# A change to a kernel

A Trainium2 kernel in Tile. Each change is traced through the code before it is run; then its result is given, and at the end why.

## The inputs

From the reference program:

~~~python
D_MODEL = 1024
BATCH = 1
SEQ = 2048
DEPTH = 2
DEC_BATCH = 8
DEC_SEQ = 8
PAST_LEN = 4096
PAGE_SIZE = 128
N_A = DEPTH // 2
N_B = DEPTH - N_A
D_RNN = D_MODEL
N_RNN_BLOCKS = 8
RNN_BLOCK = D_RNN // N_RNN_BLOCKS
CONV_W = 4
RGLRU_C = 8.0
N_HEADS = 16
HEAD_DIM = D_MODEL // N_HEADS
D_ATTN = N_HEADS * HEAD_DIM
Q_BLOCK = 128
EPS = 1e-6
kernel_name = "hawk_fox_yoco_step"
_drawn_inputs = setup_inputs
def setup_inputs(seed: int = 0) -> dict:
    key = jax.random.key(seed)
    ks = list(jax.random.split(key, 32))
    f32 = jnp.float32
    n_pages = PAST_LEN // PAGE_SIZE
    n_used = DEC_BATCH * n_pages
    n_pool = n_used + n_used // 4
    nrm = lambda k, s, sc: jax.random.normal(k, s, f32) * sc
    x_prompt = nrm(ks[0], (BATCH, SEQ, D_MODEL), 1.0)
    x_sample = nrm(ks[1], (DEC_BATCH, DEC_SEQ, D_MODEL), 1.0)
    b_f = jax.random.uniform(ks[2], (N_HEADS,), f32, 1.0, 6.0)
    cache_k = nrm(ks[3], (n_pool, PAGE_SIZE, N_HEADS, HEAD_DIM), 1.0)
    cache_v = nrm(ks[4], (n_pool, PAGE_SIZE, N_HEADS, HEAD_DIM), 1.0)
    cache_logf = jax.nn.log_sigmoid(nrm(ks[5], (n_pool, PAGE_SIZE, N_HEADS), 1.0) + b_f)
    state_rnn = nrm(ks[6], (N_A, DEC_BATCH, D_RNN), 0.5)
    state_conv = nrm(ks[7], (N_A, DEC_BATCH, CONV_W - 1, D_RNN), 1.0)
    page_table = jax.random.permutation(ks[8], n_pool)[:n_used].reshape(DEC_BATCH, n_pages).astype(jnp.int32)
    p_lam = jax.random.uniform(ks[9], (N_A, D_RNN), f32, 0.9, 0.999)
    return {
        "x_prompt": x_prompt,
        "x_sample": x_sample,
        "cache_k": cache_k,
        "cache_v": cache_v,
        "cache_logf": cache_logf,
        "state_rnn": state_rnn,
        "state_conv": state_conv,
        "page_table": page_table,
        "a_pre_norm": 1.0 + nrm(ks[10], (N_A, D_MODEL), 0.05),
        "a_post_norm": 1.0 + nrm(ks[11], (N_A, D_MODEL), 0.05),
        "a_w_in": nrm(ks[12], (N_A, D_MODEL, 2 * D_RNN), D_MODEL ** -0.5),
        "a_conv_w": nrm(ks[13], (N_A, CONV_W, D_RNN), CONV_W ** -0.5),
        "a_conv_b": nrm(ks[14], (N_A, D_RNN), 0.02),
        "a_w_ga": nrm(ks[15], (N_A, N_RNN_BLOCKS, RNN_BLOCK, RNN_BLOCK), RNN_BLOCK ** -0.5),
        "a_b_ga": nrm(ks[16], (N_A, D_RNN), 0.1),
        "a_w_gx": nrm(ks[17], (N_A, N_RNN_BLOCKS, RNN_BLOCK, RNN_BLOCK), RNN_BLOCK ** -0.5),
        "a_b_gx": nrm(ks[18], (N_A, D_RNN), 0.1),
        "a_lambda": jnp.log(p_lam) - jnp.log1p(-p_lam),
        "a_w_out": nrm(ks[19], (N_A, D_RNN, D_MODEL), D_RNN ** -0.5),
        "kv_norm": 1.0 + nrm(ks[20], (D_MODEL,), 0.05),
        "w_kv": nrm(ks[21], (D_MODEL, 2 * D_ATTN + N_HEADS), D_MODEL ** -0.5),
        "b_f": b_f,
        "b_pre_norm": 1.0 + nrm(ks[22], (N_B, D_MODEL), 0.05),
        "b_post_norm": 1.0 + nrm(ks[23], (N_B, D_MODEL), 0.05),
        "b_w_in": nrm(ks[24], (N_B, D_MODEL, 2 * D_ATTN), D_MODEL ** -0.5),
        "b_w_out": nrm(ks[25], (N_B, D_ATTN, D_MODEL), D_ATTN ** -0.5),
    }
def setup_inputs(seed=0):
    import zlib
    import numpy as np
    out = dict(_drawn_inputs(seed))
    spreads = {}
    factors = {}
    for name, (base, spread) in spreads.items():
        noise = np.random.default_rng([zlib.crc32(name.encode()), seed]).standard_normal(out[name].shape)
        drawn = base * np.exp(spread * noise) if base else spread * noise
        out[name] = __import__('jax').numpy.asarray(drawn.astype(out[name].dtype))
    for name, factor in factors.items():
        out[name] = (out[name] * factor).astype(out[name].dtype)
    return out
~~~

## The kernel

This version passes the check below. Parts that the changes do not touch are left out, as marked.

~~~python
from contextlib import ExitStack
from functools import partial
from itertools import islice
import concourse.bass as bass
import concourse.tile as tile
from concourse import mybir
from concourse.bass import ds
from concourse.masks import make_identity
from concourse._compat import with_exitstack
F32 = mybir.dt.float32
F32R = mybir.dt.float32r
I32 = mybir.dt.int32
# ... lines 13 to 17 left out
P = 128
D = 1024
KB = 8
SEQ = 2048
DB = 8
DS = 8
NSAMP = DB * DS
H = 16
HD = 64
# ... lines 27 to 29 left out
WC = 256 + H
EPS = 1e-6
RSQRT_MAGIC = 1597463007.0
CHUNKS_A = (1024, 1024)
A0_BUFS = 4
CHUNKS_B = (1024, 512, 512)
B_ORDER = [("k", 0)] + [("q", c) for c in range(4)] + [("k", 1), ("v", 0), ("v", 1), ("k", 2), ("k", 3), ("v", 2), ("v", 3)]
B_ORDER += [("g", c) for c in range(4)]
B_ENDS = B_ORDER[:9] + B_ORDER[12:] + B_ORDER[9:12]
SHARE = 1.13
SPAN = 0.9
LEAD = 18
RAMP = 8
NS = 3
SHARE0 = 2.0
LEFT = 16
# ... lines 46 to 52 stand in the diff
AFT = 14
class Turns:
    def __init__(self, nc, pattern):
        table = {"V": nc.vector, "G": nc.gpsimd, "A": nc.scalar}
        self.engines = [table[c] for c in pattern]
        self.i = 0
    def __call__(self):
        e = self.engines[self.i % len(self.engines)]
        self.i += 1
        return e
SYNC = mybir.DependencyInfo(mybir.DependencyClass.Sync, mybir.DependencyReason.DATA)
ORDER = mybir.DependencyInfo(mybir.DependencyClass.NoSync, mybir.DependencyReason.DATA)
def f(ap):
    return ap.bitcast(F32)
@with_exitstack
def tile_hawk_fox(
    ctx: ExitStack,
# ... lines 70 to 74 left out
):
    nc = tc.nc
    V, A, G, T, S = nc.vector, nc.scalar, nc.gpsimd, nc.tensor, nc.sync
    def cp(eng, out, in_):
        if eng is A:
            A.copy(out, in_)
        elif eng is G:
            G.tensor_scalar(out, in_, 1.0, 0.0, op0=ALU.mult, op1=ALU.add)
        else:
            V.tensor_copy(out, in_)
    def tt(eng, out, a, b, op):
        eng.tensor_tensor(out, a, b, op=op)
# ... lines 87 to 90 left out
    def paged():
        return tc.issue_after(place["S"]) if "S" in place else ExitStack()
    def together(mms, after=(), beside=False):
        first = mms[0]().ins
        for d in after:
            tc.add_manual_dep(first, d.ins.name, SYNC)
        if beside:
            behind("T", first)
        with tc.high_priority(), tc.issue_after(first):
            for mm in mms[1:]:
                mm()
# ... lines 102 to 111 left out
    class SC:
        def __init__(self, i, t0, n, width):
# ... lines 114 to 120 left out
            self.groups = [(lo, hi - lo) for lo, hi in zip(edges, edges[1:])]
            self.mh = max(w for _, w in self.groups)
# ... lines 123 to 131 left out
    for s in sca:
        s.oh, s.ol = ({c0: dt_(f"o{x}{s.i}_{c0}", [D, C]) for c0, C in s.groups} for x in "hl")
    xh_d, xl_d = (dt_(f"x{x}d", [CHUNKS_B[2] // P, P, KB, P]) for x in "hl")
    og_d = [dt_(f"ogd{qc}", [D, 512]) for qc in range(SEQ // 512)]
    x1s_d = dt_("x1s", [NSAMP, D])
    x1_d = dt_("x1", [SEQ, D])
    kd_d, qd_d = dt_("kd", [D, 2, SEQ]), dt_("qd", [D, 2, SEQ])
    sg_d = dt_("sgd", [D, SEQ])
    v_d = dt_("vd", [SEQ, D])
    nc_d = dt_("ncd", [H, 3, SEQ])
    ks_d, vs_d = dt_("ksd", [NSAMP, D]), dt_("vsd", [NSAMP, D])
    qs_d = dt_("qsd", [DB, 32, 4, KB, DS])
    pd_d = [dt_(f"pd{i}", [4, 32, 4, 512]) for i in range(2)]
    c_d = dt_("cd", [2, 4, 4, DB, NPG // 4, 256])
    cn_d = dt_("cnd", [H, NSAMP])
# ... lines 147 to 153 left out
    gv = ct("gv", [P, KB, 43])
    hb_ga, hb_gx = ct("hb_ga", [P, KB]), ct("hb_gx", [P, KB])
    nsp4, psp4 = ct("nsp4", [P, KB]), ct("psp4", [P, KB])
    bfB = ct("bfB", [P, H])
    halo = ct("halo", [P, KB, 3])
    G.memset(halo[:, :, :], 0.0)
    hcar = ct("hcar", [P, KB])
    G.memset(hcar[:, :], 0.0)
    ccar = ct("ccar", [H, 1])
    G.memset(ccar[:, :], 0.0)
    st_s = ct("st_s", [P, KB, 32])
    st_p = ct("st_p", [P, KB, 4])
    sgs = ct("sgs", [P, KB, NSAMP])
    oTs = ct("oTs", [P, KB, NSAMP])
# ... lines 168 to 170 left out
    def sbuf(es, name, side=None):
        return es.enter_context(tc.tile_pool(name=name, bufs=1, side=side, reuse_waits="tile"))
    def banks(es, name, n):
        return es.enter_context(tc.tile_pool(name=name, bufs=n, space=PSUM, reuse_waits="tile"))
    psum = {}
    def mmp(name="mm"):
        return psum["mm"].tile([P, 512], F32, name=name, tag="mm", bufs=4)
    def tpp(name="tp"):
        return psum["mm"].tile([P, 512], F32, name=name, tag="tp", bufs=2)
    small = ctx.enter_context(tc.tile_pool(name="small", bufs=4))
    def rsqrt(ss, m, scale, post=None, w=1):
        mt, y, t = (small.tile([P, 4], F32, name=f"nr_{c}", tag=f"nr_{c}")[:m, :w] for c in "myt")
        V.tensor_scalar(mt, ss, scale, EPS, op0=ALU.mult, op1=ALU.add)
        V.tensor_scalar(y.bitcast(I32), mt.bitcast(I32), -0.5, RSQRT_MAGIC, op0=ALU.mult, op1=ALU.add)
        for it in range(3):
            if w == 1:
                V.scalar_tensor_tensor(t, y, mt, y, op0=ALU.mult, op1=ALU.mult)
            else:
                tt(V, t, y, y, ALU.mult)
                tt(V, t, t, mt, ALU.mult)
            V.tensor_scalar(t, t, -0.5, 1.5, op0=ALU.mult, op1=ALU.add)
            if it == 2 and post is not None:
                V.scalar_tensor_tensor(y, y, post, t, op0=ALU.mult, op1=ALU.mult)
            else:
                tt(V, y, y, t, ALU.mult)
        return y
    def log1p_into(pool, out, e, shape):
# ... lines 198 to 201 left out
        tt(V, s_[:], s_[:], e, ALU.mult)
        tt(V, z_[:], s_[:], s_[:], ALU.mult)
        V.tensor_scalar(out, z_[:], 1.0 / 17, 1.0 / 15, op0=ALU.mult, op1=ALU.add)
        for c in (13, 11, 9, 7, 5, 3):
            tt(V, out, out, z_[:], ALU.mult)
            V.tensor_scalar(out, out, 1.0, 1.0 / c, op0=ALU.mult, op1=ALU.add)
        tt(V, out, out, z_[:], ALU.mult)
        V.scalar_tensor_tensor(out, out, 1.0, s_[:], op0=ALU.add, op1=ALU.mult)
        V.tensor_scalar(out, out, 2.0, 0.0, op0=ALU.mult, op1=ALU.add)
    lin = ExitStack()
    psum["dec"] = banks(ctx, "psd", 2)
    psum["mm"] = banks(lin, "mm0", 6)
    def prologue():
        with tc.tile_pool(name="pro", bufs=1, side="right") as pro:
            rows = pro.tile([43, D], F32, name="rows")
            S.dma_start(rows[0:1, :], a_pre_norm)
            S.dma_start(rows[1:5, :], a_conv_w[0])
            S.dma_start(rows[5:6, :], a_conv_b)
            S.dma_start(rows[6:7, :], a_b_ga)
            S.dma_start(rows[7:8, :], a_b_gx)
            S.dma_start(rows[8:9, :], a_lambda)
            S.dma_start(rows[9:10, :], kv_norm.rearrange("(o d) -> o d", o=1))
            S.dma_start(rows[10:11, :], b_pre_norm)
            S.dma_start(rows[11:35, :], state_conv[0].rearrange("b j d -> (b j) d"))
            S.dma_start(rows[35:43, :], state_rnn[0])
            tp = mmp()
            for k in range(KB):
                T.transpose(tp[:, k * 43:(k + 1) * 43], rows[:, k * P:(k + 1) * P], ident[:43, :43])
            V.tensor_copy(gv[:, :, :].rearrange("p k c -> p (k c)"), tp[:, :KB * 43])
            V.tensor_scalar(hb_ga[:, :], gv[:, :, 6], 0.5, 0.0, op0=ALU.mult, op1=ALU.add)
            V.tensor_scalar(hb_gx[:, :], gv[:, :, 7], 0.5, 0.0, op0=ALU.mult, op1=ALU.add)
            S.dma_start(bfB[:, :], b_f.rearrange("(o h) -> o h", o=1).broadcast_to([P, H]))
    def decays():
        lam = gv[:, :, 8]
        e = small.tile([P, KB], F32, name="sp_e", tag="sp_e")
        sp = small.tile([P, KB], F32, name="sp_l", tag="sp_l")
        V.scalar_tensor_tensor(e[:, :], lam, -1.0, lam, op0=ALU.mult, op1=ALU.max)
        A.activation(e[:, :], e[:, :], AF.Exp, scale=-1.0)
        log1p_into(small, sp[:], e[:], [P, KB])
        V.tensor_scalar(e[:, :], lam, -1.0, 0.0, op0=ALU.mult, op1=ALU.max)
        tt(V, sp[:, :], sp[:, :], e[:, :], ALU.add)
        V.tensor_scalar(nsp4[:, :], sp[:, :], -4.0, 0.0, op0=ALU.mult, op1=ALU.add)
        V.tensor_scalar(psp4[:, :], sp[:, :], 4.0, 0.0, op0=ALU.mult, op1=ALU.add)
    def cache_sums(pro):
# ... lines 246 to 251 left out
        for b4 in range(2):
            idx = pro.tile([P, 1], I32, name="idx", tag="idx", bufs=1)
            S.dma_start(idx[:, :], page_table[b4 * 4:(b4 + 1) * 4].rearrange("b (p o) -> (b p) o", o=1))
            lg = pro.tile([P, P, H], F32, name="lg", tag="lg", bufs=1)
# ... lines 256 to 260 left out
            yield
            tot = pro.tile([P, H], F32, name="tot", tag="tot", bufs=1)
# ... lines 263 to 281 left out
    class Later:
        def __init__(self):
            self.t, self.q = 0, []
        def after(self, d, fn):
            self.q.append((self.t + d, fn))
# ... lines 287 to 295 left out
    later = Later()
    def evac_pair(ph, pl, ps, engh=None, engl=None):
# ... lines 298 to 314 left out
    class Weights:
        def __init__(self, parts, g=None):
# ... lines 317 to 326 left out
        def split(self):
# ... lines 328 to 348 left out
    class Feed:
# ... lines 350 to 357 left out
        def split(self):
# ... lines 359 to 363 left out
    class Out:
# ... lines 365 to 376 left out
        def split(self, n):
# ... lines 378 to 388 left out
        def product(self, ps, m, j, oh, ol):
            mm3(ps[:m, :], lambda k: oh[:, k, :m], lambda k: ol[:, k, :m],
                lambda k: self.t[j * 4 + k // 2][0][:, k % 2, :], lambda k: self.t[j * 4 + k // 2][1][:, k % 2, :], KB)
# ... lines 392 to 395 left out
    def sumsq(pool, srcs, m):
        parts = small.tile([P, 2], F32, name="sq2", tag="sq2")
# ... lines 398 to 410 left out
    class Norm0:
# ... lines 412 to 425 left out
        def norm(self, n):
            todo = list(range(self.n, min(self.n + n, len(self.s.tiles))))
# ... lines 428 to 430 left out
            parts = small.tile([P, 2, 4], F32, name="sq8", tag="sq8")
# ... lines 432 to 447 left out
        def turned(self, xs, todo):
            while todo:
# ... lines 450 to 455 left out
                todo = self.norm(2)
                yield done
    def phase_a1(s, xs, a0, covered, feed, wk, out, then, begin):
# ... lines 459 to 504 left out
        def scan(n, c0, C, a, w, ti, tg):
# ... lines 506 to 519 left out
            oh = wk.tile([P, mh], F32R, name="oh", tag="oh", bufs=2)
            ol = wk.tile([P, mh], F32R, name="ol", tag="ol", bufs=2)
# ... lines 522 to 600 left out
    def states(s, pool):
        for st, cnt, done in ((st_s, 32, s.i == 0), (st_p, 4, s is sca[-1])):
            if not done:
                continue
            for j in range(2):
                so = pool.tile([32, 512], F32, name="so", tag="so")
                sl = slice(j * 512, (j + 1) * 512)
# ... lines 608 to 617 left out
    def phase_a2(s, out, pool, put):
        lds, yps = {}, {}
        def load(i):
# ... lines 621 to 623 left out
            oh = pool.tile([P, KB, P], F32R, name="ohT", tag="ohT", bufs=2)
            ol = pool.tile([P, KB, P], F32R, name="olT", tag="olT", bufs=2)
# ... lines 626 to 632 left out
        def product(i, j):
            col, m, samp, tok = s.tiles[i]
            ps = mmp("y")
            out.product(ps, m, j, lds[i][0], lds[i][1])
            yps[i, j] = ps
        def post(i):
# ... lines 639 to 641 left out
            x1 = pool.tile([P, D], F32, name="x1", tag="x1", bufs=2)
            ss = sumsq(pool, y, m)
            r = rsqrt(ss[:m], m, 0.25 / D, post=0.5)
            for j in range(2):
                sl = slice(j * 512, (j + 1) * 512)
# ... lines 647 to 652 left out
        def finish(i):
            col, m, samp, tok = s.tiles[i]
            xt = lds[i][2]
            dst = put(s.g0 + col)
            if len(dst) == 3:
                turn(xt, m, *dst)
            else:
                th = pool.tile([P, KB, P], F32R, name="thT", tag="thT")
                tl = pool.tile([P, KB, P], F32R, name="tlT", tag="tlT")
                turn(xt, m, th, tl, 0)
                for t, d in ((th, xh_d), (tl, xl_d)):
                    S.dma_start(d[dst[0] // P], f(t[:, :, :m]))
# ... lines 665 to 720 left out
    def phase_b(s, x, feed, nk, early, order):
# ... lines 722 to 725 left out
        with ExitStack() as es:
# ... lines 727 to 743 left out
            def token_major(kind, cc):
# ... lines 745 to 749 left out
                for i, (col, m, samp, tok) in enumerate(s.tiles):
# ... lines 751 to 759 left out
                    sl = slice(cc * 256, (cc + 1) * 256)
                    dst = (ks_flat if samp else kp_flat[tok:tok + m]) if isk else (vs_flat if samp else vp_flat[tok:tok + m])
# ... lines 762 to 831 left out
        G.affine_select(lb3, lb3, pattern=[[-DS, DB], [0, DS]], compare_op=ALU.is_ge, fill=0.0, base=0,
                        channel_multiplier=1)
        G.affine_select(lb3, lb3, pattern=[[DS, DB], [1, DS]], compare_op=ALU.is_ge, fill=0.0, base=0,
                        channel_multiplier=-1)
        ps = mmp("cn")
# ... lines 837 to 841 left out
        for _ in gen:
# ... lines 843 to 864 left out
    def decode(es, turns, nraw, nktr, ahead):
# ... lines 866 to 890 left out
        last, qbs = [], {}
        def bank(name, tag="d"):
            return psum["dec"].tile([P, 512], F32, name=name, tag=tag, bufs=1)
# ... lines 894 to 935 left out
        def keys(t, xs):
# ... lines 937 to 944 left out
            def scores(g, pp, kt):
                sp = bank("dS", "d" if ahead or pp == 0 else "o")
                def score(h, x, a):
                    blk = (h * 2 + x) * 32
                    return T.matmul(sp[a * 32:(a + 1) * 32, h * P:(h + 1) * P], qw[:, pp * 2 + h // 2, h % 2 * 2 + x, :],
                                    kt[:, :, a, blk:blk + 32], start=(x == 0), stop=(x == 1))
                together([partial(score, h, x, a) for h in range(4) for x in range(2) for a in range(4)], beside=True)
                sv = t.sc[:, g * 4:(g + 1) * 4, pp * 4:(pp + 1) * 4, :].rearrange("p n h i -> p h n i")
                tt(V, sv, sp[:, :].rearrange("p (h n i) -> p h n i", h=4, n=4), sv, ALU.subtract)
                V.tensor_reduce(gmx[:, g, pp * 4:(pp + 1) * 4], sv, axis=AX.XY, op=ALU.max)
            def new_scores(raw):
# ... lines 956 to 958 left out
                def score(h, x):
                    blk = (h * 2 + x) * 32
                    return T.matmul(sp[:32, h * DS:(h + 1) * DS], qw[:, h // 2, h % 2 * 2 + x, :], kx[:, blk:blk + DS],
                                    start=(x == 0), stop=(x == 1))
                together([partial(score, h, x) for h in range(8) for x in range(2)])
                tt(V, t.cn[:, :, :], sp[:DS, :64].rearrange("p (h j) -> p h j", h=8), t.cn[:, :, :], ALU.subtract)
                tt(V, t.cn[:, :, :], t.cn[:, :, :], maskN[:, :].unsqueeze(1).to_broadcast([DS, 8, DS]), ALU.add)
                V.tensor_reduce(gmx[:DS, 2, :], t.cn[:, :, :], axis=AX.X, op=ALU.max)
            for x in xs:
                g, n = divmod(x, 4)
                if n == 0:
                    t.kts = [pool.tile([P, 4, 4, 256], F32, name="ktr", tag="ktr", bufs=nktr) for _ in range(2)]
                raw, _ = pages(cache_k, b, hg, x)
# ... lines 972 to 974 left out
                for pp in range(2):
                    behind("V", V.transpose(t.kts[pp][:, n], raw[:, :, pp * 256:(pp + 1) * 256]).ins)
                    if n == 3:
                        dl.after(1 + pp, lambda g=g, pp=pp, kt=t.kts[pp]: scores(g, pp, kt))
# ... lines 979 to 981 left out
                    yield QK
        def softmax(t):
# ... lines 984 to 987 left out
            while dl.q:
                dl.tick()
                yield HOP
            V.tensor_reduce(mx[:, :8], gmx[:, :, :].rearrange("p g h -> p h g"), axis=AX.X, op=ALU.max)
            mp = bank("dm")
            T.transpose(mp[:, :P], mx[:, :], ident[:, :])
# ... lines 994 to 996 left out
            T.matmul(mp[:, P:P + 8], mr[:, :, :].rearrange("h a q -> h (a q)"), ident[:, :8], start=True, stop=True)
# ... lines 998 to 1001 left out
            yield 3 * HOP
            ss = pool.tile([P, 2, 8], F32, name="dss", tag="dss")
            tt(V, t.cn[:, :, :], t.cn[:, :, :], nm[:DS, :].unsqueeze(2).to_broadcast([DS, 8, DS]), ALU.add)
            A.activation(pn[:DS, :, :DS], t.cn[:, :, :], AF.Exp)
            V.tensor_reduce(ss[:DS, 1, :], pn[:DS, :, :DS], axis=AX.X, op=ALU.add)
            for j in range(4):
                for h in (2 * j, 2 * j + 1):
                    A.activation(t.sc[:, :, h, :], t.sc[:, :, h, :], AF.Exp, bias=nm[:, h:h + 1], accum_out=ss[:, 0, h:h + 1])
                if t.next:
                    place_q(*t.next, j)
                yield HOP
            tt(V, ss[:DS, 0, :], ss[:DS, 0, :], ss[:DS, 1, :], ALU.add)
            dg = pool.tile([P, 8, DS], F32, name="ddg", tag="ddg")
            tt(V, dg[:, :, :], ss[:, 0, :].unsqueeze(2).to_broadcast([P, 8, DS]),
               qmask[:, :].unsqueeze(1).to_broadcast([P, 8, DS]), ALU.mult)
            sp = bank("dsum")
            T.matmul(sp[:, :64], ones[:, :], dg[:, :, :].rearrange("p h q -> p (h q)"), start=True, stop=True)
# ... lines 1019 to 1023 left out
            if ahead:
                for _ in range(4):
                    yield 0
            sx = pool.tile([P, 4, 8, 8, DS], F32, name="sx", tag="sx")
            pd = pd_d[t.odd]
            with paged() if ahead else ExitStack():
# ... lines 1030 to 1035 left out
            A.copy(pc[:32, :].rearrange("p (h q) -> p h q", h=8), pt[:, :, :DS])
            t.sx = sx
        def values(t, xs):
# ... lines 1039 to 1043 left out
            def products(i, raw, came):
                def mm(d, a):
                    c = ((i + d) % 2 * 2 + a) * 32
                    return T.matmul(op[c:c + 32, :256], sx[:, d, i // 4, a * 4:(a + 1) * 4, :].rearrange("p h q -> p (h q)"),
                                    raw[:, d, a * 256:(a + 1) * 256],
                                    start=(i + d < 2), stop=(i + d == NPG - 1))
                together([partial(mm, d, a) for d in range(4) for a in range(2)], came, True)
            def new_products(raw):
                for a in range(2):
                    T.matmul(op[a * 32:(a + 1) * 32, :256], pc[:, a * 32:(a + 1) * 32], raw[:, a * 256:(a + 1) * 256],
                             start=False, stop=True)
            for x in xs:
                raw, came = t.raws.pop(0) if t.raws else pages(cache_v, b, hg, x)
                dl.after(2 if ahead and x == 0 else 1, lambda i=x * 4, raw=raw, came=came: products(i, raw, came))
                if x == 5:
                    t.rown = new_rows(vs_d, b, hg)
                yield 2 * PV
                dl.tick()
                yield 2 * PV
            if xs[-1] < 7:
                return
            dl.after(1, lambda: new_products(t.rown))
            dl.flush()
            ob = pool.tile([P, 256], F32, name="ob", tag="ob")
            A.copy(ob[:, :], op[:, :256])
            yield PV
            sp = bank("dres")
            for pr in range(4):
                T.matmul(sp[:, pr * 16:(pr + 1) * 16], ob[:, pr % 2 * P:(pr % 2 + 1) * P], sel[:, pr * 16:(pr + 1) * 16],
                         start=True, stop=True)
            for h2 in range(2):
# ... lines 1075 to 1077 left out
                tt(V, oTs[hp, hg * 4:(hg + 1) * 4, b * DS:(b + 1) * DS], pv_[:, :, h2, :], rv[:, :, h2, :], ALU.mult)
        def period(p, t, n):
# ... lines 1080 to 1082 left out
            for who, x in (("v", 5), ("k", 0), ("v", 6), ("k", 1), ("v", 7), ("k", 2), ("k", 3), ("v", 0), ("k", 4),
                           ("v", 1), ("k", 5), ("v", 2), ("k", 6), ("v", 3), ("k", 7), ("v", 4)):
                if (who, x) == ("v", 0):
                    yield from chain_
                if who == "k" and n:
                    yield from keys(n, [x])
                elif who == "v" and (t if x < 5 else p):
                    yield from values(t if x < 5 else p, [x])
                if x > 4 or who == "k" and x < 4:
                    yield from islice(chain_, 2)
        fetch_q(turns[0][0])
        for pr in range(4):
            place_q(*turns[0], pr)
        ts = [Turn(it) for it in range(len(turns))]
        begin(ts[0])
        yield from keys(ts[0], range(8))
        if ahead:
            for p, t, n in zip([None] + ts, ts, ts[1:] + [None]):
                yield from period(p, t, n)
            yield from values(ts[-1], [5, 6, 7])
        else:
            for t, n in zip(ts, ts[1:] + [None]):
                yield from softmax(t)
                yield from values(t, range(8))
                if n:
                    begin(n)
                    yield from keys(n, range(8))
    def attention(es):
        pool = sbuf(es, "att")
        ps3 = psum["att"]
        ops2 = ps3.tile([P, 512], F32, name="ops", tag="ops", bufs=1)
        ps3.tile([P, 512], F32, name="st", tag="st", bufs=2)
        pool.tile([P, 512], F32, name="acc", tag="acc", bufs=NACC)
        pool.tile([P, 512], F32, name="p", tag="p", bufs=NP)
        pool.tile([P, 512], F32, name="oT", tag="oT", bufs=5)
        pool.tile([P, 512], F32, name="sgt", tag="sgt", bufs=2)
        vvs = [pool.tile([P, 8, HD], F32, name=f"vvt{i}") for i in range(3)]
        kas = [pool.tile([P, SEQ // 2], F32R, name=f"ka{i}") for i in range(3)]
        kbs = [pool.tile([P, SEQ], F32R, name="kbt0")]
        qbs = [pool.tile([P, 512], F32R, name=f"qbt{i}") for i in range(NQ)]
        maskb = pool.tile([P, 512], F32, name="maskb")
        kbs.append(pool.tile([P, SEQ], F32R, name="kbt1"))
        for i in range(NQ):
            if i % 3 == 0 and i < 6:
                kb = kbs[i // 3]
                G.memset(f(kb[64:P, :]), 0.0)
                G.memset(f(kb[96:100, :]), 1.0)
# ... lines 1130 to 1134 left out
                G.affine_select(maskb[:, :], maskb[:, :], pattern=[[-1, 512]], compare_op=ALU.is_ge, fill=NEG, base=384,
                                channel_multiplier=1)
        identB, causal = (pool.tile([P, P], mybir.dt.bfloat16, name=n) for n in ("identB", "causal"))
        V.tensor_copy(identB[:, :], ident[:, :])
        G.memset(causal[:, :], 0.0)
        G.affine_select(causal[:, :], causal[:, :], pattern=[[1, P]], compare_op=ALU.is_ge, fill=NEG, base=0,
                        channel_multiplier=-1)
        sel = pool.tile([P, 4, P], F32R, name="sel16")
        rr = pool.tile([P, 512], F32R, name="r16")
        mrows = [pool.tile([P, P], F32, name=f"mrow{i}") for i in range(2)]
        for t in (f(sel[:, :, :]), f(rr[:, :]), mrows[0][:, :], mrows[1][:, :]):
            G.memset(t, 0.0)
        for h2 in range(2):
            tt(V, sel[:16, :, h2 * HD:(h2 + 1) * HD], ident[:16, h2 * 4:h2 * 4 + 4].unsqueeze(2).to_broadcast([16, 4, HD]),
# ... lines 1149 to 1156 stand in the diff
        def halves(h):
            return ((0, half), (half, SEQ)) if h == 0 else ((0, SEQ),)
        queue = [A]
        def load_keys(h):
            kb = kbs[h % 2]
            loaded.add(h)
# ... lines 1163 to 1175 stand in the diff
            queue[0].dma_start(f(qbs[u % NQ][0:64, :]), qd_d[h * HD:(h + 1) * HD, 0, qc * 512:(qc + 1) * 512])
        def load_low(u):
            if u < len(units):
                h, qc = units[u]
                qa = qas[u] = pool.tile([P, 512], F32R, name="qa", tag="qa", bufs=4)
                queue[0].dma_start(f(qa[:, :]), qd_d[h * HD:(h + 1) * HD, :, qc * 512:(qc + 1) * 512].rearrange("d x t -> (d x) t"))
        def top(u, j, ck):
            h, qc = units[u]
            assert h in loaded and u < done[1]
            kb, qb = kbs[h % 2], qbs[u % NQ]
            if (j, ck) == (0, 0):
                mxs[u] = small.tile([P, 4, 4], F32, name="mxs", tag="mxs")
            mx = mxs[u]
            w = 512 if ck < qc else (j + 1) * P
            ps = ps3.tile([P, 512], F32, name="sx", tag="sx", bufs=3)
            T.matmul(ps[:, :w], qb[0:96, j * P:(j + 1) * P], kb[0:96, ck * 512:ck * 512 + w], start=True, stop=True)
            if ck < qc:
# ... lines 1193 to 1196 left out
            if j == 3 and ck == qc:
                later.after(1, lambda: tops(u))
        def tops(u):
            h, qc = units[u]
            m = mrows[u % 2]
            V.tensor_reduce(m[:, :4], mxs.pop(u)[:, :, :qc + 1], axis=AX.X, op=ALU.max)
            def row():
                ps = ps3.tile([P, 512], F32, name="mps", tag="sx", bufs=3)
                T.transpose(ps[:, :P], m[:, :], ident[:, :])
                for j in range(4):
                    A.mul(qbs[u % NQ][96:100, j * P:(j + 1) * P], ps[:4, :P], less[:, j:j + 1])
            later.after(1, row)
        accs, a_l = [], Turns(nc, ADD)
        def finish(u, ops, acc):
            h, qc = units[u]
            pr, h2 = divmod(h, 2)
            if u % 8 == 0:
                oTs_["sums"] = pool.tile([P, 32], F32, name="sums", tag="sums", bufs=2)
            sums = oTs_["sums"]
            if h2 == 0:
                oTs_[qc] = pool.tile([P, 512], F32, name="oT", tag="oT", bufs=5)
            oT = oTs_[qc][h2 * HD:(h2 + 1) * HD, :].rearrange("d (a r c) -> d a r c", a=2, r=2)
            for r in range(2):
                A.copy(oT[:, :, r, :], ops[r * HD:(r + 1) * HD, :].rearrange("d (a c) -> d a c", a=2))
            accs.append((qc, acc))
            if len(accs) == 4 or h == H - 1:
                later.after(2, lambda todo=accs[:]: total(h2, sums, todo, h >= H - 2))
                accs.clear()
            if u >= len(units) - 4:
                later.after(5, lambda oT=[oTs_[qc]]: norm(pr, sums, qc, 1, oT))
            elif u % 8 == 7:
                later.after(5, lambda oT=[oTs_[c] for c in range(4)]: norm(pr, sums, 0, 4, oT))
        def total(h2, sums, todo, single):
            ps = ps3.tile([P, 512], F32, name="tot", tag="sx", bufs=3)
            for qc, acc in todo:
                T.matmul(ps[qc * 32:(qc + 1) * 32, :], ones[:, :32], acc[:, :], start=True, stop=True)
            cs = pool.tile([P, 512], F32, name="cs", tag="p", bufs=NP)
            rows = slice(0, P) if len(todo) == 4 else slice(qc * 32, (qc + 1) * 32)
            A.copy(cs[rows, :], ps[rows, :])
            if single:
                for qc, acc in todo:
                    j = qc * 2 + h2
                    S.dma_start(sums[j * 16:(j + 1) * 16, :], cs[qc * 32:qc * 32 + 1, :].rearrange("o (r c) -> o r c", r=16))
            else:
                S.dma_start(sums[h2 * HD:(h2 + 1) * HD, :], cs[:, :].rearrange("(q z) (r c) -> z q r c", z=32, r=16)[0])
        def norm(pr, sums, q0, n, oT):
# ... lines 1243 to 1246 left out
            tt(V, rs[1][ps_, :], sums[ps_, :], f(rs[0][ps_, :]), ALU.subtract)
# ... lines 1248 to 1250 left out
            def gate(qc, sg):
                ps = ps3.tile([P, 512], F32, name="rp", tag="sx", bufs=3)
                T.matmul(ps[:, :], sel[:, qc, :], rr[:, :], start=True, stop=True)
                tt(G, sg[:, :], sg[:, :], oT[qc - q0][:, :], ALU.mult)
                tt(V, sg[:, :], sg[:, :], ps[:, :], ALU.mult)
                def store():
                    with paged():
                        S.dma_start(og_d[qc][pr * P:(pr + 1) * P, :], sg[:, :])
                if n == 4:
                    later.after(AFT, store)
                else:
                    store()
            def fetch(qc):
                sg = pool.tile([P, 512], F32, name="sgt", tag="sgt", bufs=2)
                with paged():
                    S.dma_start(sg[:, :], sg_d[pr * P:(pr + 1) * P, qc * 512:(qc + 1) * 512])
                later.after(3, lambda: gate(qc, sg))
            for qc in range(q0, q0 + n):
                later.after((3 + 2 * (qc % 2) + (AFT + 7) * (qc // 2) if n == 4 else 2 * (qc - q0)), lambda qc=qc: fetch(qc))
        tasks = [(u, j, ck) for u, (h, qc) in enumerate(units) for j in range(4) for ck in range(qc + 1)]
        nks = [(qc + 1) * 4 for _, qc in units]
        start = [sum(nks[:u]) for u in range(len(units))]
        done = [0, 0, 0]
        def advance(tick):
            need = 0
            for u in range(len(units)):
                need = max(need, start[u] + nks[u] - 2 * max(0, start[u] - min(LEAD, RAMP + tick) - tick))
                if start[u] > tick + 40:
                    break
            while done[0] < min(need, len(tasks)):
                u, j, ck = tasks[done[0]]
                while done[1] <= min(u + 1, len(units) - 1):
                    load_unit(done[1])
                    done[1] += 1
                top(u, j, ck)
                done[0] += 1
# ... lines 1287 to 1302 stand in the diff
                wide[0] += 1
# ... lines 1304 to 1311 stand in the diff
                if tick < (start[v - 2] if v < 4 else min(max(start[v - 2], start[v - 3] + AFT), start[v] - 3)):
                    break
                with paged():
# ... lines 1315 to 1326 stand in the diff
                kx = slice(k % 8 * P, (k % 8 + 1) * P)
                ps = scores_bank()
                place["T"] = T.matmul(ps[:, lo:], ka[:, kx], qa[:, lo:], start=True, stop=False).ins
                T.matmul(ps[:, lo:], kb[:, ks], qb[:, lo:], start=False, stop=(k < qc * 4))
# ... lines 1331 to 1360 stand in the diff
                later.tick()
                if k + sum(nks[u - u % 4:u]) == 0 and h + 1 < H:
                    load_keys(h + 1)
                yield 4.1 * (512 - lo) * 0.42 + (done[0] - before) * 213
    lent, dec_done = {}, []
    rows = [(NSAMP, None, x1s_d[:, :], ys_flat)]
    rows += [(P, t, x1_d[t:t + P], yp_flat[t:t + P]) for t in range(SEQ - P, -1, -P)]
    proj = {}
    def project_ready(es):
        pool = sbuf(es, "projw", "right")
        proj["g"] = pool.tile([P, D], F32, name="bpostB")
        S.dma_start(proj["g"][:, :], b_post_norm.broadcast_to([P, D]))
        out = proj["out"] = Out(b_w_out[0], 0).place(pool)
        with ExitStack() as st:
# ... lines 1375 to 1377 left out
            for i in range(8):
                yield 2000
                out.split(i + 1)
    def project(es):
        bpostB, out = proj["g"], proj["out"]
        def tiled(t):
            return t.rearrange("p (k t) -> p k t", k=KB)
        def gated_rows(i, og):
            m, t, res, _ = rows[i]
            if t is None:
                tt(V, og[:, :, :m], oTs[:, :, :], sgs[:, :, :], ALU.mult)
            else:
                S.dma_start(og[:, :, :], og_d[t // 512][:, t % 512:t % 512 + P].rearrange("(k p) t -> p k t", p=P))
        def residual(i, x1):
            m, t, res, _ = rows[i]
            S.dma_start(x1[:m, :], res)
        def split(i, og, oh, ol):
            m = rows[i][0]
            cp(A, oh[:, :, :m], og[:, :, :m])
            tt(V, ol[:, :, :m], og[:, :, :m], f(oh[:, :, :m]), ALU.subtract)
        def post(i, pool, yps, x1, y):
            m, t, res, dst = rows[i]
            ss = sumsq(pool, yps, m)
# ... lines 1401 to 1419 stand in the diff
                fn(i, *(sets[i % 2][n] for n in names))
        for i in range(2):
            part(i, gated_rows, "og")
            part(i, residual, "x1")
        part(0, split, "og", "oh", "ol")
        for i in range(len(rows)):
            b = sets[i % 2]
            yps = []
            for j in range(2):
                ps = b["ps"](j)
                out.product(ps, rows[i][0], j, b["oh"], b["ol"])
                yps.append(ps)
                if j == 0:
                    part(i + 2, gated_rows, "og")
                    part(i + 1, split, "og", "oh", "ol")
            post(i, pool, yps, b["x1"], b["y"])
            part(i + 2, residual, "x1")
            if i == 3:
                later.flush()
    a_in = [[(0, a_w_in[0, :, n * P:(n + 1) * P]), (P, a_w_in[0, :, D + n * P:D + (n + 1) * P])] for n in range(KB)]
    b_cols = {"k": (w_kv, 0, 9), "v": (w_kv, D, 9), "q": (b_w_in[0], 0, 10), "g": (b_w_in[0], D, 10)}
    def b_in(order):
        todo = [([(0, src[:, c0 + c * 256:c0 + (c + 1) * 256])], g) for kind, c in order for src, c0, g in [b_cols[kind]]]
        todo[0][0].append((256, w_kv[:, 2 * D:]))
        return todo
    def recur(s, a0, xs, covered, ex, out, then, begin, ready=None):
        with ExitStack() as ek:
            wk = sbuf(ek, f"a1_{s.i}")
            xs.extend(alloc_groups(sbuf(ex, f"xa_{s.i}"), s, len(xs), len(s.groups)))
            feed = Feed([(a_in[n],) for n in range(KB)])
# ... lines 1450 to 1456 left out
            phase_a1(s, xs, a0, covered, feed, wk, out, turnover, begin)
    def shared(parts, nk, early=False):
        with ExitStack() as es:
            i = parts[0][0].i
            wpool["st"], wpool["ns"] = sbuf(es, f"wb_{i}"), 1 if i == 0 else NS
            feed = Feed([w for *_, order in parts for w in b_in(order)])
            feed.fetch()
            feed.fetch()
            for s, x, order in parts:
                yield from phase_b(s, x(), feed, nk, early, order)
    def steps(gen, n):
        for _ in range(n):
            next(gen)
    es0, es1, xe0, te0, wo = (ExitStack() for _ in range(5))
    a00 = Norm0(sca[0], sbuf(es0, "a0_0", "right"))
    todo = a00.norm(2)
    out = Out(a_w_out[0], 4)
    x0, a2 = [], []
    def turn0():
        es0.close()
        a2.append(phase_a2(sca[0], out, sbuf(te0, "a2_0", "right"), lambda g: (*x0, g)))
        out.place(sbuf(wo, "wo_0", "right"))
    xs = []
    recur(sca[0], a00.turned(xs, todo), xs, 0, ExitStack(), out, turn0, lambda: next(a2[0]), prologue)
# ... lines 1481 to 1483 left out
    turns = [(b, 0) for b in range(FIRST)]
    turns += [(b, hg) for b in range(DB) for hg in range(2) if (b, hg) not in turns]
    wslots[:] = [w for w in wslots if w[0] is wkept]
# ... lines 1487 to 1492 left out
    for make, name in ((lambda p: logf(scb[0], p), "z_0"), (cache_sums, "past")):
        with ExitStack() as es:
            for _ in make(sbuf(es, name, "right")):
# ... lines 1496 to 1499 left out
    dec = ExitStack()
    side = Side(decode(dec, turns[:FIRST], 2, 2, False))
    side.along(gen, FIRST * TURN / 320000 * SHARE0, 120 - done - LEFT)
    side.upto(1e12)
    dec.close()
    wst = sbuf(stage, "stage2", "right")
    a01 = Norm0(sca[1], sbuf(es1, "a0_1", "right"))
    todo = a01.norm(3)
    ex, xs = ExitStack(), []
    xs.extend(alloc_groups(sbuf(ex, "xg_1", "right"), sca[1], 0, 1))
    steps(gen, AHEAD)
    a01 = a01.turned(xs, todo)
# ... lines 1512 to 1515 left out
    wslots.append((wst, 3))
    xe1, te1, wo = ExitStack(), ExitStack(), ExitStack()
    out = Out(a_w_out[0], 4)
    x1, a2 = [], []
    lim, end = scb[1].g0, scb[1].g0 + scb[1].cols
    def turn1():
        es1.close()
        a2.append(phase_a2(sca[1], out, sbuf(te1, "a2_1", "right"),
                           lambda g: (*(t[:, (g - lim) // P] for t in x1), 0) if g < end else (g - end,)))
        out.place(sbuf(wo, "wo_1", "right"))
    recur(sca[1], a01, xs, covered, ex, out, turn1, lambda: next(a2[0]))
    xpool = sbuf(xe1, "xb1")
    x1.extend(xpool.tile([P, scb[1].cols // P, KB, P], F32R, name=f"x{x}", tag=f"x{x}") for x in "hl")
    drain(a2[0])
    wo.close()
    wslots[:] = [w for w in wslots if w[0] is wkept]
    def back():
        for j in range(4):
            for t, d in zip(x1, (xh_d, xl_d)):
                S.dma_start(f(t[:, j]), d[j])
        return x1
    gen = shared([(scb[1], lambda: x1, B_ENDS), (scb[2], back, B_ORDER)], 9)
    steps(gen, 6)
    te1.close()
# ... lines 1540 to 1546 stand in the diff
    side = Side(beside())
    share = SHARE * (16 - FIRST) * TURN / (1024 / 128 * 24 * 4112 * 0.42 + 950000)
    side.along(gen, share)
    xe1.close()
    wkeep.close()
    lin.close()
    psum["att"] = banks(att, "psa", 6)
    cost = sum(4.1 * 0.42 * (512 - max(0, k - qc * 4) * P) + 213 for qc in range(4) for k in range(4 * qc + 4)) * H
    side.along(attention(att), ((16 - FIRST) * TURN - side.spent) / (cost * SPAN))
    place.clear()
    side.upto(1e12)
    project(last)
    att.close()
    last.close()
# ... lines 1561 to 1565 left out
def build(inputs):
# ... lines 1567 to 1569 left out
    from concourse import mybir as _mybir
    nc = _bacc.Bacc("TRN2", target_bir_lowering=False, num_devices=1)
    arrays, args = {}, []
    for name in _INS:
        a = _np.ascontiguousarray(inputs[name])
        arrays[f"in_{name}_dram"] = a
        args.append(nc.dram_tensor(f"in_{name}_dram", a.shape, _mybir.dt.from_np(a.dtype), kind="ExternalInput").ap())
    for i, shape in enumerate(_OUTS):
        args.append(nc.dram_tensor(f"out_{i}_dram", shape, F32, kind="ExternalOutput").ap())
# ... lines 1579 to 1581 left out
def kernel(**inputs):
    from concourse.bass_utils import run_bass_kernel_spmd as _run
# ... lines 1584 to 1586 left out
~~~

## The check

Each version is built for the chip and then run in the instruction-level simulator with its race detector on. The run must end, and the outputs must be finite and agree with the reference within bounds. A version can fail by a data race, a semaphore race, a deadlock, NaN or inf, wrong values, a read of memory that it has not written, or a refusal by the build. The simulator fills memory that was never written with NaN and refuses most reads of bytes that still belong to an earlier tile. Tile gives a tile its slot at its first write; tiles of one tag take their slots in the order in which the code first writes them, while other ready work may be reordered; a deadlock over slots is found when the kernel is built. The race detector takes semaphore waits and drains, with what follows from them, as order. Queue order serves between TensorE's matmuls and transposes, except in the row-tile case below; on another engine it does not order a compute instruction's write after an earlier compute instruction's read, whatever the distance. It also counts as data races, when nothing orders them, two engines on one PSUM bank and 32-partition quadrant, reads included; two matmuls from different row tiles of one tiling mode into one bank and quadrant; and two Pool instructions in which different Q7 cores both read or both write the same 16 partitions, the cores being counted from each operand's start partition. A wait on an engine's compute instruction covers its earlier compute instructions. Most reads of SBUF or PSUM bytes last written under another tensor's name are refused, padding included.

## Change 1, to the kernel above

~~~diff
--- before.py
+++ after.py
@@ -46,7 +46,8 @@
 AHEAD = 8
 FIRST = 3
 NACC = 5
-NP = 6
+NP = 10
+GROUP = 8
 ADD = "G"
 OG = 1
 NQ = 6
@@ -1149,8 +1150,9 @@
                ident[:16, 8 + h2 * 4:12 + h2 * 4].unsqueeze(2).to_broadcast([16, 4, HD]), ALU.add)
         less = pool.tile([4, 4], F32, name="less")
         V.tensor_scalar(less[:, :], ident[:4, :4], -1.0, 0.0, op0=ALU.mult, op1=ALU.add)
-        lent["psum"], lent["res"], lent["high"] = ps3, f(kbs[0][:, :]), kas[0]
-        units = [(h, qc) for h in range(H) for qc in ((0, 1, 2, 3) if h == 0 else (3, 2, 1, 0))]
+        lent["psum"], lent["res"], lent["split"] = ps3, f(kbs[0][:, :]), (kas[0], kas[2])
+        lent["out"] = [vvs[i][:, :, :].rearrange("p k d -> p (k d)") for i in (0, 2)]
+        units = [(h, qc) for h in range(H) for qc in ((0, 1, 2, 3) if h % 2 == 0 else (3, 2, 1, 0))]
         qas, mxs, oTs_ = {}, {}, {}
         half = SEQ // 2
         loaded = set()
@@ -1163,13 +1165,14 @@
             for lo, hi in halves(h):
                 queue[0].dma_start(f(kb[0:64, lo:hi]), kd_d[h * HD:(h + 1) * HD, 1, lo:hi])
                 queue[0].dma_start(f(kb[64:67, lo:hi]), nc_d[h, :, lo:hi])
-        def lower(h, k):
+        def place_of(h, k):
             return h % 2 if k < 8 else 2
-        def load_part(h, k0, k1):
-            queue[0].dma_start(f(kas[lower(h, k0)][:, k0 % 8 * P:((k1 - 1) % 8 + 1) * P]),
-                               kd_d[h * HD:(h + 1) * HD, :, k0 * P:k1 * P].rearrange("d x t -> (d x) t"))
-            queue[0].dma_start(vvs[lower(h, k0)][:, k0 % 8:(k1 - 1) % 8 + 1, :],
-                               v_d[k0 * P:k1 * P, h * HD:(h + 1) * HD].rearrange("(k p) d -> p k d", p=P))
+        def load_ka(queue, h, k0, k1):
+            queue.dma_start(f(kas[place_of(h, k0)][:, k0 % 8 * P:((k1 - 1) % 8 + 1) * P]),
+                            kd_d[h * HD:(h + 1) * HD, :, k0 * P:k1 * P].rearrange("d x t -> (d x) t"))
+        def load_vv(queue, h, k0, k1):
+            queue.dma_start(vvs[place_of(h, k0)][:, k0 % 8:(k1 - 1) % 8 + 1, :],
+                            v_d[k0 * P:k1 * P, h * HD:(h + 1) * HD].rearrange("(k p) d -> p k d", p=P))
         def load_unit(u):
             h, qc = units[u]
             assert u < done[2] + NQ
@@ -1287,16 +1290,29 @@
         load_keys(0)
         tick = 0
         advance(-1)
-        load_part(0, 0, 8)
-        load_part(0, 8, 16)
+        for k in (0, 8):
+            load_ka(queue[0], 0, k, k + 8)
+            load_vv(queue[0], 0, k, k + 8)
         load_low(0)
         load_low(1)
         queue[0] = S
         for _ in range(3):
             later.tick()
             yield 300
-        ops = acc = None
-        pair = []
+        group, sums_of = [], {}
+        def products(todo):
+            def mm(u, k, lo, p, r):
+                h, qc = units[u]
+                a0 = (lo // P + 1 - r) // 2
+                return T.matmul(ops2[r * HD:(r + 1) * HD, u % 2 * 256 + a0 * P:u % 2 * 256 + 256],
+                                vvs[place_of(h, k)][:, k % 8, :],
+                                p[:, :].rearrange("p (a r c) -> p a r c", a=2, r=2)[:, a0:, r, :],
+                                start=(k == 0), stop=(k == nks[u] - 2 + r))
+            together([partial(mm, u, k, lo, p, r) for u, k, lo, p, _ in todo for r in range(2) if lo <= (2 + r) * P],
+                     [todo[-1][4]])
+            for u, k, *_ in todo:
+                if k == nks[u] - 1:
+                    finish(u, ops2[:, u % 2 * 256:u % 2 * 256 + 256], sums_of.pop(u))
         wide = [0]
         def scores_bank():
             if dec_done:
@@ -1304,8 +1320,15 @@
                 if wide[0] % 2:
                     return psum["dec"].tile([P, 512], F32, name="st", tag="do"[wide[0] // 2 % 2], bufs=1)
             return ps3.tile([P, 512], F32, name="st", tag="st", bufs=2)
-        lows = [2]
-        parts = sorted((h * 40 + t, h + 1, k0, k1) for h in range(H - 1) for t, k0, k1 in ((16, 0, 8), (46, 8, 12), (50, 12, 16)))
+        lows, parts = [2], []
+        for h in range(1, H):
+            steps_ = [(-24, S, load_ka, 0, 8), (-24, S, load_vv, 0, 8)]
+            if h % 2:
+                steps_ += [(1, A, load_ka, 8, 12), (2, A, load_ka, 12, 16), (4, A, load_vv, 8, 16)]
+            else:
+                steps_ += [(4, S, load_ka, 8, 12), (5, S, load_vv, 8, 12), (10, S, load_ka, 12, 16), (11, S, load_vv, 12, 16)]
+            parts += [(h * 40 + t, q, fn, h, k0, k1) for t, q, fn, k0, k1 in steps_]
+        parts.sort(key=lambda x: x[0])
         def loads():
             while lows[0] < len(units):
                 v = lows[0]
@@ -1315,12 +1338,13 @@
                     load_low(v)
                 lows[0] += 1
             while parts and tick >= parts[0][0]:
-                with paged():
-                    load_part(*parts.pop(0)[1:])
+                _, queue_, fn, *which = parts.pop(0)
+                with paged() if queue_ is S else ExitStack():
+                    fn(queue_, *which)
         for u, (h, qc) in enumerate(units):
             for k in range(nks[u]):
                 loads()
-                ka, kb = kas[lower(h, k)], kbs[h % 2]
+                ka, kb = kas[place_of(h, k)], kbs[h % 2]
                 qa, qb = qas[u], qbs[u % NQ]
                 lo = max(0, k - qc * 4) * P
                 ks = slice(k * P, (k + 1) * P)
@@ -1331,30 +1355,20 @@
                 if k >= qc * 4:
                     T.matmul(ps[:, lo:lo + P], identB[:, :], causal[:, :], start=False, stop=True)
                 done[2] = u + (k == nks[u] - 1)
+                p = pool.tile([P, 512], F32, name="p", tag="p", bufs=NP)
+                group.append((u, k, lo, p, A.activation(p[:, lo:], ps[:, lo:], AF.Exp)))
                 if k == 0:
-                    p = acc = pool.tile([P, 512], F32, name="acc", tag="acc", bufs=NACC)
+                    first = p
+                elif k == 1:
+                    acc = sums_of[u] = pool.tile([P, 512], F32, name="acc", tag="acc", bufs=NACC)
+                    tt(a_l(), acc[:, lo:], first[:, lo:], p[:, lo:], ALU.add)
+                    if lo:
+                        cp(G, acc[:, :lo], first[:, :lo])
                 else:
-                    p = pool.tile([P, 512], F32, name="p", tag="p", bufs=NP)
-                pair.append((k, lo, p, A.activation(p[:, lo:], ps[:, lo:], AF.Exp)))
-                def product(u=u, h=h, todo=pair, acc=acc, last=(k == nks[u] - 1)):
-                    nonlocal ops
-                    if todo[0][0] == 0:
-                        ops = ops2[:, u % 2 * 256:u % 2 * 256 + 256]
-                    def mm(k, lo, p, r):
-                        a0 = (lo // P + 1 - r) // 2
-                        return T.matmul(ops[r * HD:(r + 1) * HD, a0 * P:], vvs[lower(h, k)][:, k % 8, :],
-                                        p[:, :].rearrange("p (a r c) -> p a r c", a=2, r=2)[:, a0:, r, :],
-                                        start=(k == 0), stop=(last and k == todo[-1][0] - 1 + r))
-                    together([partial(mm, k, lo, p, r) for k, lo, p, _ in todo for r in range(2) if lo <= (2 + r) * P],
-                             [todo[-1][3]])
-                    for k, lo, p, _ in todo:
-                        if k:
-                            tt(a_l(), acc[:, lo:], acc[:, lo:], p[:, lo:], ALU.add)
-                    if last:
-                        finish(u, ops, acc)
-                if k % 4 == 3:
-                    later.after(2, product)
-                    pair = []
+                    tt(a_l(), acc[:, lo:], acc[:, lo:], p[:, lo:], ALU.add)
+                if len(group) == GROUP:
+                    later.after(2, partial(products, group))
+                    group = []
                 before = done[0]
                 advance(tick)
                 tick += 1
@@ -1401,19 +1415,16 @@
             r = rsqrt(ss[:m], m, 0.25 / D, post=0.5)
             for j in range(2):
                 sl = slice(j * 512, (j + 1) * 512)
-                V.scalar_tensor_tensor(y[:m, sl], yps[j][:m, :], r[:m, 0:1], bpostB[:m, sl], op0=ALU.mult, op1=ALU.mult)
-                tt(V if i == len(rows) - 1 and j == 1 else G, y[:m, sl], y[:m, sl], x1[:m, sl], ALU.add)
-                if i == len(rows) - 1:
-                    S.dma_start(dst[:, sl], y[:m, sl])
-            if i < len(rows) - 1:
-                S.dma_start(dst, y[:m, :])
+                V.scalar_tensor_tensor(y[j][:m, :], yps[j][:m, :], r[:m, 0:1], bpostB[:m, sl], op0=ALU.mult, op1=ALU.mult)
+                tt(V if i == len(rows) - 1 and j == 1 else G, y[j][:m, :], y[j][:m, :], x1[:m, sl], ALU.add)
+                S.dma_start(dst[:, sl], y[j][:m, :])
         pool = sbuf(es, "proje", "right")
         sets = [dict(og=pool.tile([P, KB, P], F32, name="ogT"), x1=pool.tile([P, D], F32, name="x1"),
                      oh=pool.tile([P, KB, P], F32R, name="ohT"), ol=pool.tile([P, KB, P], F32R, name="olT"),
-                     y=pool.tile([P, D], F32, name="yo"),
+                     y=[pool.tile([P, 512], F32, name=f"yo{j}") for j in range(2)],
                      ps=lambda j: psum["dec"].tile([P, 512], F32, name="y", tag="do"[j], bufs=1)),
-                dict(og=tiled(lent["res"][:, :D]), x1=lent["res"][:, D:], oh=tiled(lent["high"][:, :]),
-                     ol=pool.tile([P, KB, P], F32R, name="olT1"), y=pool.tile([P, D], F32, name="yo1"),
+                dict(og=tiled(lent["res"][:, :D]), x1=lent["res"][:, D:], oh=tiled(lent["split"][0][:, :]),
+                     ol=tiled(lent["split"][1][:, :]), y=lent["out"],
                      ps=lambda j: lent["psum"].tile([P, 512], F32, name="y", tag="st", bufs=2))]
         def part(i, fn, *names):
             if i < len(rows):
@@ -1540,7 +1551,7 @@
     stage.close()
     dec, att, last = ExitStack(), ExitStack(), ExitStack()
     def beside():
-        yield from decode(dec, turns[FIRST:], 5, 2, True)
+        yield from decode(dec, turns[FIRST:], 4, 2, True)
         dec.close()
         dec_done.append(True)
         yield from project_ready(last)
~~~

### Trace

1. Hunks in order.
 - `NP` goes from 6 to 10 (tag "p", [P,512] F32), and `GROUP = 8` is new.
 - `lent` now lends `kas[0]`, `kas[2]`, `vvs[0]` and `vvs[2]`. Even heads run qc 0,1,2,3 and odd heads 3,2,1,0.
 - `load_part` splits into `load_ka` and `load_vv`.
 - `products` takes groups that may span units, writing `ops2` halves `u % 2`. `parts` gets a new timetable over queues S and A.
 - The inner loop always allocates `p`. `acc` starts at k == 1, adds are issued at once, and `later.after(2, partial(products, group))` fires every 8 blocks.
 - `project` uses two [P,512] `y` tiles per set, and set 1 is built from lent tiles.
 - `decode` gets nraw 4 in place of 5.

2. Space. "p" grows by 4 × 2 KiB = 8 KiB. If `pages` allocates nraw raw tiles of [P,4,512] F32, one fewer returns 8 KiB. The pages tag is left out. In `proje`, olT1 and yo1 (4 KiB each) go, and `yo` splits evenly. No growth is visible.

3. Can a group hold three units? Even heads have 4|8|12|16 blocks, so their groups are u0+half u1, half u1+4 of u2, 8 of u2, then u3 twice. Odd heads have 16|12|8|4, so the groups are 8, 8, 8, 4+4, 4+4. At most two units meet, in different `ops2` halves. `start=(k == 0)` of the second clears the bank's bits in its quadrants, but the first unit's sum is complete by then and the Trainium skill's PSUM page says only bits are cleared, not data. `finish(u)` is traced before unit u+2 rewrites that half. The sums are right.

4. Stop flags and columns. For the last k, lo=384: r=0 is skipped (384 > 256), and r=1 uses a0=1, which is block 3. For lo=128, r=0 starts at block 2 and r=1 at block 1. All columns lie in `p[:, lo:]`. Stop falls on nks-2 and nks-1, as each half's last matmul.

5. Slots of "p". At most 8 plus 2 later blocks are live before `products` is traced, which is 10. `cs` is taken two ticks after `products`, when only a few p tiles are live. No slot cycle.

6. `acc` with NACC=5. Let r be the block number within a head. The old head's `total` is traced by r=43 counted from that head's start, when four old accs and the new unit's acc (k=1 at r=41) are live. The next is written at r=45 at the earliest, on an ascending head. Five are enough. At k=1 with qc=0, lo=128, and `cp(G, acc[:, :lo], first[:, :lo])` fills the rest, so acc is complete.

7. `oT` with bufs=5. With T0 the pair's last finish, gates come at T0+11, +13, +32 and +34. New tiles come at T0+8, +16, +24 and +40. The live counts are 5, 4, 5 and 4, so it fits exactly.

8. Do loads overwrite live keys? Place h%2 is loaded at h*40-24, and its previous head h-2 ended at h*40-40. Place 2 on odd h: ka comes at +1 and +2, after the previous head's scores. vv comes at +4, after the last products (by +1). The first score use is r=8. On even h, place 2 was last used by the scores at r=27 of the odd head and by the products of the group ending r=31, and is next needed at r=20. `load_low` waits beyond start[v-3], so four qa buffers serve. `load_unit`: at tick s-11 unit s+3 is loaded while done[2] is s-2, and 3 < 4 holds. These close.

9. Lent tiles. Head 15 uses place 1 for k<8 and place 2 above. The last use of `vvs[2]` in products is u61 k 8..11, in the group ending r=31, traced before the loop ends. The last pending group (u62 k4..7 and u63) reads only `vvs[1]`. `kas[0]`, `vvs[0]` and `kbs[0]` belong to head 14 or earlier. The views are 1024 and 512 wide, as used, and `vvs` is F32, legal for V and G.

10. Does the longer group delay anything that `project` relies on? `later.flush()` comes only at the end of project's i == 3. Rows 1..4 read `og_d[3]`. Row 5 has t = 2048 - 5*128 = 1408, so it reads `og_d[2]`. `part(i + 2, gated_rows, "og")` at i=3, j=0 traces that read before the flush. Who writes head pair 7 of `og_d[2]`? Unit 61 (h=15, qc=2) does, through finish → `later.after(5, norm)` → `fetch` at delay 0 → `later.after(3, gate)` → `store()` at once, since n == 1.

11. Count it in head 15, with t=r before each tick. Before the change, u61 ended at r=27. Products were due at 29, norm at 34 and gate at 38, which is inside the loop.
 After the change, u61's last block is k=11 at r=27, in the group of r=24..31. `later.after(2, ...)` is set at r=31, due 33. Norm is due 38, fetch runs at 39 and gate is due 42. The last `later.tick()` is at r=39. `tick` is among the left-out lines. If it increments first, it reaches t=40. If it checks first, it serves up to 39. Either way gate 42 is not run in the loop.

12. Can another line run it? After the final `yield`, `attention` ends. Then come `place.clear()`, `side.upto(1e12)` and `project(last)`. Decode ticks `dl`, not `later`. The printed lines of `project` have no tick before the flush. `Side`, `mm3` and part of `project_ready` are left out. The printed code shows no earlier drain.

13. Follow it. The read of `og_d[2][:, 384:512]` covers rows 896..1023 (pr=7), whose only write is the pending store. Tile orders that later store after the read, so the read meets DRAM that was never written. The same holds on every schedule, since the order is the traced one. Units 62 and 63 are needed from row 9 on, after the flush, and are safe.

14. Decode's raw count. `t.raws` and `pages` are left out, so whether 4 suffices cannot be settled. No printed line shows a cycle.

15. Weighing. Slots, PSUM halves and key loads close. The certain fault on the printed lines is the late `og_d[2]` store, late by one or more ticks, with the reservation that an unseen tick would save it. Forecast: project's row 5 reads unwritten scratch, which is NaN in the simulator, and this is met first as a read of unwritten memory.

Verdict before the run: it reads memory that it has not written, or goes out of bounds (chance of passing: 30 in 100).

### Result

The version produced NaN or inf.

~~~text
NonfiniteError: ogd2_73 has 16384 nan elements, 12.5%
~~~

## Trying a fix

Steps 10 to 13 found it: `ogd2_73` is `og_d[2]`, and 16384 NaNs, 12.5% of row 5's 128 × 1024 read, are head pair 7's missing 128 × 128. Group size 8 set it off; head 15 needs its old 4-block dispatch, which also keeps units 62 and 63 apart.

~~~diff
--- before.py
+++ after.py
@@ -1367,5 +1367,5 @@
                 else:
                     tt(a_l(), acc[:, lo:], acc[:, lo:], p[:, lo:], ALU.add)
-                if len(group) == GROUP:
+                if len(group) == (4 if h == H - 1 else GROUP):
                     later.after(2, partial(products, group))
                     group = []
~~~

Head 14 ends on a full group, so head 15 starts empty. Unit 61 then closes at r=27, its products run at 29, norm at 34 and the store at 38, inside the loop and before row 5's read. Units 62 and 63 finish four ticks apart, before row 9 by the flush. Fewer p tiles wait, so slots get no tighter. The remaining risk is a hidden fault in lines left out or in the lent tiles, which seems small. Chance of passing: 86 in 100.

The patched version passed the check.

The run confirms that storing head pair 7 of `og_d[2]` before row 5's read is enough; the patched version was not run on a chip. The patch cures the fault and gives up groups of eight in head 15. "head 15 needs its old 4-block dispatch" is too strong: `later.flush()` after `i == 2` would also precede that read (not run). That units 62 and 63 must be kept apart is a guess at left-out lines of `norm`, not tested alone.

## Why change 1 failed

A store traced after a read cannot feed it: Tile orders the accesses as the code writes them, which here puts row 5's read of head pair 7's rows in `og_d[2]` before their only write. Before the change, `if k % 4 == 3` handed over unit 61's last blocks early enough for the store to be traced inside the loop, with no help from the flush. A chip would be harmed too, since the read takes whatever the scratch holds (not run).

The trace in hindsight. Steps 10 to 13 decided it, and what step 11 concludes from its count holds. The run ended as NaN. The last clause of step 15, that the fault "is met first as a read of unwritten memory", was therefore false, and so was the kind of failure named in the verdict. Step 11 left the counting inside `tick` open, and step 12 rested on left-out lines (`Side`, `mm3`, part of `project_ready`) for the absence of another drain; the result shows that nothing ran the store in time. The pass of the patched version, which keeps nraw 4, `NP = 10` and the lent tiles, settles the open doubt of step 14 and agrees with steps 2, 5 and 9.

To carry over. When a change enlarges the groups behind a deferred-work queue, recount for the last units the tick at which their final store is traced, and compare it with the loop's last tick and with the first consumer traced before the flush.
